# Transformer layer step: attention branches, gated mixing, and a gated feed-forward block

A Trainium2 kernel in Tile, and a series of changes to it. Each change is traced through the code, then its result is given.

The kernel runs one layer over 1,024 prompt rows and 64 sample rows: index scores and key selection, memory attention, a pooled branch, selected attention, an output projection and a SiLU-gated feed-forward. Most matrix products use high and low F32R parts on TensorE; ScalarE, VectorE and GpSimd split operands and normalise, and ScalarE and VectorE evict PSUM. The feed-forward handles 11 pairs of weight blocks with a seven-product scheme: `hidden` (and `direct` for set 0 of pairs 0 and 1) forms each pair's products and stores them to `u_d`, while `down_load`, `down_sums` and `down_store` prepare combined down weights in `s_d`. The last loop reads `u_d`, `s_d` and `w_down` through `down_block`, accumulates over the pairs in eight PSUM banks and adds the result to `yl`. Data dependences on tiles, slot releases and the issue edges of `tc.issue_after` order the work.

## The inputs

The reference program's inputs, by name, type and shape:

~~~text
x_prompt: float32 [1, 1024, 1024]
x_sample: float32 [1, 64, 1024]
mem_prompt: float32 [1, 256, 1024]
cache_a_k: float32 [1, 1, 128, 2, 64]
cache_a_v: float32 [1, 1, 128, 2, 64]
cache_idx_k: float32 [1, 1, 128, 32]
cache_pool: float32 [1, 1, 15, 512]
cache_mem_k: float32 [1, 1, 256, 4, 128]
cache_mem_v: float32 [1, 1, 256, 4, 128]
g_mix: float32 [1, 1024]
w_in: float32 [1, 1024, 5160]
g_qa: float32 [1, 64]
g_ka: float32 [1, 64]
g_kidx: float32 [1, 32]
g_qm: float32 [1, 128]
g_mem: float32 [1, 1024]
w_mem_kv: float32 [1, 1024, 1024]
g_km: float32 [1, 128]
w_pool: float32 [1, 4, 128, 128]
s_pool: float32 [1, 512]
w_oa: float32 [1, 512, 1024]
w_ob: float32 [1, 512, 1024]
w_om: float32 [1, 512, 1024]
w_out: float32 [1, 1024, 1024]
g_ffn: float32 [1, 1024]
w_gate: float32 [1, 1024, 2816]
w_up: float32 [1, 1024, 2816]
w_down: float32 [1, 2816, 1024]
~~~

## The kernel

This version passes the check below. Parts that the changes do not touch are left out, as marked.

~~~python
from contextlib import ExitStack
import concourse.bass as bass
import concourse.tile as tile
from concourse import mybir
from concourse._compat import with_exitstack
from concourse.masks import make_identity
F32 = mybir.dt.float32
F32R = mybir.dt.float32r
AF = mybir.ActivationFunctionType
OP = mybir.AluOpType
AX = mybir.AxisListType
PSUM = bass.MemoryType.PSUM
DRAM = bass.MemoryType.DRAM
D = 1024
KT = D // 128
SEQ = 1024
DEC = 64
PAST = 128
T = SEQ + DEC
NB = 9
TS = [(b * 128, min(128, T - b * 128)) for b in range(NB)]
CH = [(0, 364), (364, 362), (726, 362)]
OCH = [(0, 384), (384, 384), (768, 320)]
SETS = [(0, 512), (512, 576)]
ACH = [(0, 256), (256, 256), (512, 288), (800, 288)]
EPS = 1e-6
HA, HDA = 8, 64
HI, DI = 8, 32
IDX_SCALE = (HI * DI) ** -0.5
NF = 2816 // 128
NP = NF // 2
NEG = -1e30
FPT, FSG = 3, 2
ACT_SEL = (3, 5, 7)
DVE_SEL = (8, 2, 4, 6)
INADM = -3.0e38
F16 = mybir.dt.float16
I32 = mybir.dt.int32
WINDOWS = (2, 4, 8, 16)
@with_exitstack
def encoder_step(ctx: ExitStack, tc: tile.TileContext, a: dict, o: list):
    nc = tc.nc
    V, A, G, PE, SP = nc.vector, nc.scalar, nc.gpsimd, nc.tensor, nc.sync
    const = ctx.enter_context(tc.tile_pool(name="const", bufs=1))
    wp = ctx.enter_context(tc.tile_pool(name="wp", bufs=1))
    wl = ctx.enter_context(tc.tile_pool(name="wl", bufs=1))
    dram = ctx.enter_context(tc.tile_pool(name="dram", bufs=1, space=DRAM))
    ps1_c = tc.tile_pool(name="ps1", bufs=1, space=PSUM)
# ... lines 49 to 51 left out
    ident = const.tile([128, 128], F32, name="ident")
    make_identity(nc, ident)
    ident_r = const.tile([128, 128], F32R, name="ident_r")
    V.tensor_copy(ident_r, ident)
    mone = const.tile([128, 1], F32, name="mone")
    V.memset(mone, -1.0)
    mhalf = const.tile([128, 8], F32, name="mhalf")
    V.memset(mhalf, -0.5)
    def bcast_row(dst, src, off, n):
        SP.dma_start(dst, bass.AP(tensor=src.tensor, offset=src.offset + off, ap=[[0, 128], [1, n]]))
    def col(name, src, n):
        t = const.tile([128, n], F32, name=name)
        SP.dma_start(t, src.rearrange("(c p) -> p c", p=128))
        return t
    def mm(dt=F32):
        return psum[0].tile([128, 512], dt, name="mm", tag="mm", bufs=n_mm[0])
    n_tr = [2]
    def tr(dt=F32):
        return psum[0].tile([128, 1024], dt, name="tr", tag="tr", bufs=n_tr[0])
    def lo_of(lo, src, hi):
        V.tensor_tensor(lo, src, hi.bitcast(F32), op=OP.subtract)
    turn = [0]
    third = [0]
    def round_hi(hi, src):
        turn[0] += 1
        if third[0] and (turn[0] % 2 or third[0] > 1):
            A.copy(hi, src)
        else:
            G.tensor_scalar(hi, src, 1.0, 1.0, op0=OP.mult, op1=OP.mult)
    def split_tiles():
        return [wl.tile([128, 1024], F32R, name=nm, tag=nm, bufs=2) for nm in ("whi", "wlo")]
    def wblock(src, shape, raw=None, hl_=None):
        n = 1
        for s in shape:
# ... lines 86 to 102 left out
    def rstd(r, ss, inv):
        G.tensor_scalar(r, ss, inv, EPS, op0=OP.mult, op1=OP.add)
        G.tensor_tensor(r, r, mhalf[:r.shape[0], :r.shape[1]], op=OP.pow)
# ... lines 106 to 113 left out
    def row_norm(pool, xt, n, g):
        h = pool.tile([128, D], F32, name="h", tag="h", bufs=2)
        ss = pool.tile([128, 1], F32, name="ss", tag="ss", bufs=3)
        A.activation(h[:n], xt[:n], AF.Square, accum_out=ss[:n])
        r = pool.tile([128, 1], F32, name="rs", tag="rs", bufs=3)
# ... lines 119 to 121 left out
    def rope(pool, out, src, n, heads, hd, C, S):
        half = hd // 2
        sz = heads * hd
        t1 = pool.tile([128, 288], F32, name="rope1", tag="rope1", bufs=1)[:n, :sz].rearrange("p (h d) -> p h d", h=heads)
        t2 = pool.tile([128, 288], F32, name="rope2", tag="rope2", bufs=1)[:n, :sz].rearrange("p (h d) -> p h d", h=heads)
# ... lines 127 to 130 left out
    def token_major(w, b, n_out):
        t0, n = TS[b]
        ps = mm()[:n, :n_out]
        matmul3(ps, [(hh[:, k, t0:t0 + n], hl[:, k, t0:t0 + n], w[0][:, k], w[1][:, k]) for k in range(KT)])
        return ps
    def tm_weights(pool, src, n, bufs=1):
        hi = pool.tile([128, KT, n], F32R, name="tmhi", tag="tmhi", bufs=bufs)
        lo = pool.tile([128, KT, n], F32R, name="tmlo", tag="tmlo", bufs=bufs)
        step = 1024 // n
        for k0 in range(0, KT, step):
            k1 = min(KT, k0 + step)
            raw = wp.tile([128, 1024], F32, name="raw", tag="raw", bufs=3)[:, :(k1 - k0) * n]
# ... lines 143 to 147 left out
    def chunks_of(n):
        return [(0, n)] if n <= 512 else [(0, n // 2), (n // 2, n // 2)]
    def bank_view(ps, n):
        c = chunks_of(n)
        return ps.rearrange("p (c x) -> p c x", x=512)[:, :len(c), :c[0][1]]
    def as_view(t, n):
        return t.rearrange("p (c x) -> p c x", x=chunks_of(n)[0][1])
    side_m = dram.tile([KT, 2, 128, T], F32, name="side_m")
    side_a = dram.tile([KT, 2, 128, T], F32, name="side_a")
    gate_b = dram.tile([KT, 128, T], F32, name="gate_b")
    q_a = dram.tile([T, 512], F32, name="q_a")
    q_m = dram.tile([T, 512], F32, name="q_m")
    k_t = dram.tile([128, 2, 2, SEQ + PAST + DEC], F32, name="k_t")
    v_a = dram.tile([T, 128], F32, name="v_a")
    mem_k = dram.tile([256, 512], F32, name="mem_k")
    mem_v = dram.tile([256, 512], F32, name="mem_v")
    def xrows(b):
        return a["x_prompt"][b * 128:(b + 1) * 128] if b < 8 else a["x_sample"]
    def raw_tile():
        return wp.tile([128, 1024], F32, name="raw", tag="raw", bufs=3)
    def head_norm(pool, ps, n, heads, hd, out):
        junk = pool.tile([128, 128], F32, name="hjunk", tag="hjunk", bufs=1)
        ss = pool.tile([128, heads], F32, name="hss", tag="hss", bufs=2)
        for h in range(heads):
            A.activation(junk[:n, :hd], ps[:, h * hd:(h + 1) * hd], AF.Square, accum_out=ss[:n, h:h + 1])
        r = pool.tile([128, heads], F32, name="hr", tag="hr", bufs=2)
# ... lines 174 to 176 left out
    def gate_block(w, xh_, xl_, ps):
        matmul3(ps, [(w[0][:, k], w[1][:, k], xh_[:, k], xl_[:, k]) for k in range(KT)])
    sel_c = tc.tile_pool(name="sel", bufs=1, side="right")
    sel = sel_c.__enter__()
    nkey = [128 * (b + 1) for b in range(8)] + [PAST + DEC]
    score = [sel.tile([128, nkey[b]], F32, name=f"score{b}") for b in range(NB)]
    hpool_c = tc.tile_pool(name="hpool", bufs=1, side="right")
    fil = hpool = hpool_c.__enter__()
    hh = hpool.tile([128, KT, T], F32R, name="hh")
    hl = hpool.tile([128, KT, T], F32R, name="hl")
    def fraw():
        return fil.tile([128, 1024], F32, name="fraw", tag="fraw", bufs=1)
    def fgate(f):
        return wblock(a["w_gates"][f], (KT, 128), fraw())
    def fps(cn):
        return psum[0].tile([128, 512], F32, name="fl", tag="fl", bufs=n_fl[0])[:, :cn]
    def fsig(w, c0, cn):
        ps = fps(cn)
        gate_block(w, hh[:, :, c0:c0 + cn], hl[:, :, c0:c0 + cn], ps)
        sg = fil.tile([128, 384], F32, name="fsg", tag="fsg", bufs=FSG)[:, :cn]
# ... lines 197 to 199 left out
    ip_c = tc.tile_pool(name="idx", bufs=1)
    ip = ip_c.__enter__()
    with tc.tile_pool(name="xphase", bufs=1) as xp:
        gmix = xp.tile([128, D], F32, name="gmix")
        for b in range(NB):
            t0, n = TS[b]
            xt = xp.tile([128, D], F32, name="xt", tag="xt", bufs=2) if b % 2 else raw_tile()
# ... lines 207 to 209 left out
            junk = xp.tile([128, D], F16, name="xjunk", tag="xjunk", bufs=1)
            ss = xp.tile([128, 1], F32, name="ss", tag="ss", bufs=3)
            A.activation(junk[:n], xt[:n], AF.Square, accum_out=ss[:n])
            r = xp.tile([128, 1], F32, name="rs", tag="rs", bufs=3)
# ... lines 214 to 222 left out
    if True:
        cosi = ip.tile([128, NB, DI], F32, name="cosi")
        sini = ip.tile([128, NB, DI], F32, name="sini")
        SP.dma_start(cosi, a["cos_i"].rearrange("(b p) d -> p b d", p=128))
        SP.dma_start(sini, a["sin_i"].rearrange("(b p) d -> p b d", p=128))
        gk = ip.tile([128, DI], F32, name="gk")
        bcast_row(gk, a["g_kidx"], 0, DI)
        w = tm_weights(ip, a["w_idx"], 296)
        kstack = ip.tile([128, SEQ + PAST + DEC], F32R, name="kstack")
        def stack_key(src, n, c0):
            k4 = ip.tile([128, 4, DI], F32R, name="k4", tag="k4", bufs=2)
# ... lines 234 to 239 left out
        ck = ip.tile([128, DI], F32, name="ck")
        SP.dma_start(ck, a["cache_idx_k"])
        stack_key(ck, 128, SEQ)
        def idx_proj(b):
            t0, n = TS[b]
            ps = token_major(w, b, 296)
            junk = ip.tile([128, DI], F32, name="junk", tag="junk", bufs=1)
            ss = ip.tile([128, 1], F32, name="ss", tag="ss", bufs=2)
            A.activation(junk[:n], ps[:, 256:288], AF.Square, accum_out=ss[:n])
            r = ip.tile([128, 1], F32, name="r", tag="r", bufs=2)
            rstd(r[:n], ss[:n], 1.0 / DI)
            qk = ip.tile([128, 9, DI], F32, name="qk", tag="qk", bufs=2)
            A.copy(qk[:n, :8].rearrange("p h d -> p (h d)"), ps[:, :256])
            V.scalar_tensor_tensor(qk[:n, 8], ps[:, 256:288], r[:n], gk[:n], op0=OP.mult, op1=OP.mult)
            wv = ip.tile([128, HI], F32, name="wv", tag="wv", bufs=4)
            A.mul(wv[:n], ps[:, 288:296], IDX_SCALE)
            qr = ip.tile([128, 9, DI], F32, name="qr", tag="qr", bufs=3)
# ... lines 257 to 259 left out
        def idx_trans(b, qr, wv):
# ... lines 261 to 264 left out
            q4 = ip.tile([128, HI, 4, DI], F32R, name="q4", tag="q4", bufs=1)
# ... lines 266 to 269 left out
            qt = ip.tile([128, HI, 128], F32R, name="qt", tag="qt", bufs=2)
# ... lines 271 to 276 left out
        def idx_scores(b, qt, wv):
# ... lines 278 to 280 left out
            for h in range(HI):
                rl = ip.tile([128, 1024], F32, name="rl", tag="rl", bufs=2)
# ... lines 283 to 300 left out
    with tc.tile_pool(name="mem", bufs=1) as mp:
        gmem = mp.tile([128, D], F32, name="gmem")
        bcast_row(gmem, a["g_mem"], 0, D)
        gkm = mp.tile([128, 128], F32, name="gkm")
        bcast_row(gkm, a["g_km"], 0, 128)
        mh = mp.tile([128, KT, 256], F32R, name="mh")
        ml = mp.tile([128, KT, 256], F32R, name="ml")
# ... lines 308 to 312 left out
        for c in range(4):
            w = tm_weights(mp, a["w_mem_kv"][c], 256)
            for i in range(2):
# ... lines 316 to 319 left out
                kv = mp.tile([128, 2, 128], F32, name="kv", tag="kv", bufs=2)
# ... lines 321 to 330 left out
    bp_c = tc.tile_pool(name="bmix", bufs=1)
    bp = bp_c.__enter__()
    bh = bp.tile([128, 4, T], F32R, name="bh")
    bl = bp.tile([128, 4, T], F32R, name="bl")
    if True:
        W0 = 15 + SEQ + 15
        E_ = W0 + DEC
        phl_c = tc.tile_pool(name="phl", bufs=1)
        phl = phl_c.__enter__()
        pwh = phl.tile([128, 4, 128], F32R, name="pwh")
        pwl = phl.tile([128, 4, 128], F32R, name="pwl")
        with tc.tile_pool(name="pool", bufs=1) as pp:
            fix = pp.tile([128, 4, 16], F32, name="fix")
# ... lines 344 to 346 left out
            hc = pp.tile([128, 4, 15], F32, name="hc")
# ... lines 348 to 364 left out
            for g, win in enumerate(WINDOWS):
                wts = [pp.tile([128, 1024], F32R, name=nm, tag=nm, bufs=1) for nm in ("uhi", "ulo")]
                wh, wlo = wblock(a["w_ub"][g], (KT, 128), None, wts)
                e = pp.tile([128, E_], F32, name="e", tag="e", bufs=1)
# ... lines 369 to 377 left out
                if wait:
                    pooled(*wait.pop())
                ps = mm()
                PE.transpose(ps[:15, 0:128], e[:, SEQ:SEQ + 15], ident)
                PE.transpose(ps[:15, 128:256], e[:, E_ - 15:E_], ident)
                tails = pp.tile([16, 2, 128], F32, name="tails", tag="tails", bufs=1)
# ... lines 384 to 387 left out
                while step < win:
                    nxt = pp.tile([128, E_], F32, name="pw", tag="pw", bufs=2)
# ... lines 390 to 394 left out
                ph = phl.tile([128, T], F32R, name="ph", tag="ph", bufs=1)
                pl = phl.tile([128, T], F32R, name="pl", tag="pl", bufs=1)
                for d0, d1, s0 in ((0, SEQ, 15), (SEQ, T, W0)):
                    src = cur[:, s0:s0 + d1 - d0]
                    A.copy(ph[:, d0:d1], src)
                    lo_of(pl[:, d0:d1], src, ph[:, d0:d1])
                wait.append((g, ph, pl))
    with tc.tile_pool(name="qm", bufs=1) as tp:
        for half in range(2):
            w = tm_weights(tp, a["w_qm"][half], 256)
            for b in range(NB):
                if half == 0 and b == 4:
                    pooled(*wait.pop())
                t0, n = TS[b]
                ps = token_major(w, b, 256)
                qn = tp.tile([128, 2, 128], F32, name="qn", tag="qn", bufs=2)
# ... lines 411 to 413 left out
    with tc.tile_pool(name="qa", bufs=1) as qp:
        cosa = qp.tile([128, NB, HDA], F32, name="cosa")
        sina = qp.tile([128, NB, HDA], F32, name="sina")
        def tables(gname, scale=None):
            SP.dma_start(cosa, a["cos_a"].rearrange("(b p) d -> p b d", p=128))
            SP.dma_start(sina, a["sin_a"].rearrange("(b p) d -> p b d", p=128))
            g1 = qp.tile([128, HDA], F32, name="g1", tag="g1", bufs=2)
            g2 = qp.tile([128, HDA], F32, name="g2", tag="g2", bufs=2)
# ... lines 422 to 430 left out
        for half in range(2):
            w = tm_weights(qp, a["w_qa"][half], 256)
            for b in range(NB):
                t0, n = TS[b]
                ps = token_major(w, b, 256)
                qn = qp.tile([128, 4, HDA], F32, name="qn", tag="qn", bufs=2)
                head_norm(qp, ps, n, 4, HDA, qn[:n])
                qr = qp.tile([128, 4, HDA], F32, name="qr", tag="qr", bufs=2)
                rope(qp, qr[:n], qn[:n], n, 4, HDA, cosa[:, b], sina[:, b])
                SP.dma_start(q_a[t0:t0 + n, half * 256:(half + 1) * 256], qr[:n].rearrange("p h d -> p (h d)"))
        def key_split(src, n):
            kd = qp.tile([128, 2, 2, 2, HDA], F32R, name="kd", tag="kd", bufs=2)
# ... lines 443 to 446 left out
        def keys_t(kd, n, c0):
# ... lines 448 to 451 left out
            kt = qp.tile([128, 2, 2, 128], F32R, name="kt", tag="kt", bufs=2)
# ... lines 453 to 459 left out
        for b in range(NB):
            t0, n = TS[b]
            ps = token_major(w, b, 256)
            kn = qp.tile([128, 4, HDA], F32, name="qn", tag="qn", bufs=2)[:, :2]
            head_norm(qp, ps[:, :128], n, 2, HDA, kn[:n])
            kr = qp.tile([128, 4, HDA], F32, name="qr", tag="qr", bufs=2)
# ... lines 466 to 477 left out
    def fill_gate(base, dst, f0=0, f1=KT):
        for f in range(f0, f1):
            w = fgate(base + f)
            for c0, cn in CH:
                SP.dma_start(dst[f, :, c0:c0 + cn], fsig(w, c0, cn))
    def fill_ob():
        for f in range(KT):
            if f % 2 == 0:
                ow = wblock(a["w_ob"][f:f + 2].rearrange("f p k j -> p f k j"), (2, 4, 128), fraw())
            for c0, cn in CH:
                c1 = c0 + cn
                pt = fil.tile([128, 384], F32, name="fpt", tag="fpt", bufs=3)[:, :cn]
# ... lines 490 to 495 left out
    def merge_bufs(src, f, c0, c1):
        t = gp.tile([128, 2, 384], F32, name="gt", tag="gt", bufs=4)[:, :, :c1 - c0]
        SP.dma_start(t, src[f, :, :, c0:c1].rearrange("s p t -> p s t"))
        return t[:, 0], t[:, 1]
# ... lines 500 to 517 left out
    MS = 128 ** -0.5
    if True:
        moh, mol = bh, bl
        gp_c = tc.tile_pool(name="gp", bufs=1)
        gp = gp_c.__enter__()
        with tc.tile_pool(name="matw", bufs=1) as mp:
            def mem_softmax(ps, n):
                pv = ps[:n].rearrange("p (h m) -> p h m", h=2)
                mx = mp.tile([128, 2], F32, name="mx", tag="mx", bufs=3)[:n]
                V.tensor_reduce(mx, pv, axis=AX.X, op=OP.max)
                V.tensor_scalar(mx, mx, -MS, None, op0=OP.mult)
                ex = mp.tile([128, 2, 256], F32, name="ex", tag="ex", bufs=2)[:n]
                sm = mp.tile([128, 2], F32, name="sm", tag="sm", bufs=3)[:n]
# ... lines 531 to 536 left out
            def probs_t(ex, n):
                pt = mm()
                for j in range(4):
                    PE.transpose(pt[:, j * 128:j * 128 + n], ex[:, j // 2, (j % 2) * 128:(j % 2) * 128 + 128], ident[:n, :n])
                return pt.rearrange("p (j t) -> p j t", j=4)[:, :, :n]
# ... lines 542 to 552 left out
            def queries(t0, n, half):
                qn = mp.tile([128, 256], F32, name="qn", tag="qn", bufs=2)[:n]
# ... lines 555 to 559 left out
            for half in range(2):
                hs2 = slice(2 * half, 2 * half + 2)
                pt, vc = mem_tiles(mem_k, mem_v, half)
                kh = mp.tile([128, 512], F32R, name="kh", tag="kh", bufs=1)
                kl = mp.tile([128, 512], F32R, name="kl", tag="kl", bufs=1)
                A.copy(kh, pt)
                lo_of(kl, pt, kh)
                vh = mp.tile([128, 2, 256], F32R, name="vh", tag="vh", bufs=1)
                vl = mp.tile([128, 2, 256], F32R, name="vl", tag="vl", bufs=1)
                A.copy(vh, vc)
                lo_of(vl, vc, vh)
                def query_of(t):
                    ps = queries(t * 128, 128, half)
                    qh = mp.tile([128, 256], F32R, name="qh", tag="qh", bufs=2)
                    ql = mp.tile([128, 256], F32R, name="ql", tag="ql", bufs=2)
# ... lines 575 to 584 left out
                def values_of(t, ex, pp_):
                    i = t % 2
                    if i == 0:
                        pp_[:] = [mp.tile([128, 4, 256], F32R, name="ph", tag="ph", bufs=1),
                                  mp.tile([128, 4, 256], F32R, name="pl", tag="pl", bufs=1)]
# ... lines 590 to 605 left out
                def sample(t):
# ... lines 607 to 611 left out
                    if t == 2:
                        ps = queries(SEQ, 64, half)
                        qs = mp.tile([128, 128], F32, name="qss", tag="qss", bufs=1)
# ... lines 615 to 622 left out
                    if t == 6:
                        pt = probs_t(sm_[3], 64)
                        pT = mp.tile([128, 256], F32, name="pTs", tag="qn", bufs=2).rearrange("p (j t) -> p j t", j=4)
# ... lines 626 to 649 left out
    kv_c = tc.tile_pool(name="kvp", bufs=1)
    kT = kv_c.__enter__().tile([128, 2, 2, SEQ + PAST + DEC], F32R, name="kT")
    def load_keys(c0, c1):
        SP.dma_start(kT[:, :, :, c0:c1].bitcast(F32), k_t[:, :, :, c0:c1])
# ... lines 654 to 657 left out
    def select(tag, tiles, on_act):
        ns = len(tiles)
        def small(name, dt=F32):
            return hpool.tile([128, ns], dt, name=f"{name}_{tag}")
        junk = hpool.tile([128, max(nkey[b] for b in tiles)], F16, name=f"junk_{tag}")
# ... lines 663 to 688 left out
        def signed(b, n, j):
            V.tensor_scalar(score[b][:n], score[b][:n], sgn[:n, j:j + 1], None, op0=OP.mult)
# ... lines 691 to 741 left out
    ramp = hpool.tile([128, 1024], F16, name="ramp")
# ... lines 743 to 747 left out
    ps2_c = tc.tile_pool(name="ps2", bufs=1, space=PSUM)
    psum[0] = ps2_c.__enter__()
    n_mm[0], n_fl[0] = 2, 1
    kv2_c = tc.tile_pool(name="kvp2", bufs=1, side="right")
    kvp = kv2_c.__enter__()
    vb = kvp.tile([128, 10, 2, 2, HDA], F32R, name="vb")
    aoh, aol = bh, bl
    ORDER = (0, 2, 1, 3)
    KEYS_AT = {0: (384, 768), 3: (768, SEQ + PAST + DEC)}
    with tc.tile_pool(name="att", bufs=1, side="right") as ap_:
        def wide(name):
            return ap_.tile([128, 1024], F32, name=name, tag="pr", bufs=11)
# ... lines 760 to 768 left out
        def queries_t(b):
            t0, n = TS[b]
            q = ap_.tile([128, HA, HDA], F32, name="q", tag="q", bufs=2)
# ... lines 772 to 775 left out
            qs = ap_.tile([128, HA, 2, HDA], F32R, name="qs", tag="qs", bufs=1)
# ... lines 777 to 781 left out
            qT = ap_.tile([128, HA, 128], F32R, name="qT", tag="qT", bufs=2)
            A.copy(qT[:, :, :n], ps.rearrange("p (h t) -> p h t", h=HA)[:, :, :n])
            return qT
        def softmax(b, kv, qT):
            n, nk, k0 = TS[b][1], nkey[b], 0 if b < 8 else SEQ
            if True:
                probs = []
                sm = ap_.tile([128, 4], F32, name="sm", tag="sm", bufs=4)[:n]
                for g in ORDER:
                    h = kv * 4 + g
                    if nk > 512:
                        lg = tr()
                    elif g in (0, 1):
                        lp = tr()
                        lg = lp[:, :512]
                    else:
                        lg = lp[:, 512:]
                    for i, (c, cn) in enumerate(chunks_of(nk)):
                        for s in range(2):
                            PE.matmul(lg[:n, i * 512:i * 512 + cn], qT[:, h, :n], kT[:, kv, s, k0 + c:k0 + c + cn],
                                      start=s == 0, stop=s == 1)
                    pr = wide("pr")[:n, :nk]
                    mx = ap_.tile([128, 1], F32, name="mx", tag="mx", bufs=4)[:n]
                    V.tensor_tensor_reduce(as_view(pr, nk), bank_view(lg, nk)[:n], as_view(score[b][:n], nk),
                                           scale=1.0, scalar=3.4e38, op0=OP.add, op1=OP.min, accum_out=mx)
                    A.activation(pr, pr, AF.Exp, bias=mx, scale=-1.0, accum_out=sm[:, len(probs):len(probs) + 1])
                    probs.append(pr)
                G.tensor_tensor(sm, sm, mone[:n].to_broadcast([n, 4]), op=OP.pow)
                for j, pr in enumerate(probs):
                    G.tensor_scalar(pr, pr, sm[:, j:j + 1], 0.5, op0=OP.mult, op1=OP.mult)
                return probs
        def values(b, kv, probs):
            t0, n = TS[b]
            nk = nkey[b]
            blocks = [(j * 128, 128, j) for j in range(nk // 128)] if b < 8 else [(0, 128, 8), (128, 64, 9)]
            if True:
                acc = psum[0].tile([128, 512], F32, name="acc", tag="acc", bufs=1)[:, :4 * n]
                nj = len(blocks)
                for ji, (c, cn, vi) in enumerate(blocks):
                    pt = mm() if rest or ji % 3 != 2 else fps(512)
                    for i in range(4):
                        PE.transpose(pt[:cn, i * n:(i + 1) * n], probs[i][:, c:c + cn], ident[:n, :n])
                    ph = ap_.tile([128, 512], F32R, name="ph", tag="ph", bufs=3)[:cn, :4 * n]
                    pl = ap_.tile([128, 512], F32R, name="pl", tag="pl", bufs=3)[:cn, :4 * n]
                    A.copy(ph, pt[:cn, :4 * n])
                    lo_of(pl, pt[:cn, :4 * n], ph)
                    vv = vb[:cn, vi, kv].rearrange("p s d -> p (s d)")
                    for i, r in enumerate((ph, pl)):
                        PE.matmul(acc, vv, r, start=ji == 0 and i == 0, stop=ji == nj - 1 and i == 1)
                ot = ap_.tile([128, 2, 256], F32, name="ot", tag="ot", bufs=1)[:, :, :2 * n]
                A.copy(ot[0:64, 0], acc[64:128, :2 * n])
                A.copy(ot[64:128, 0], acc[0:64, 2 * n:])
                V.tensor_tensor(ot[0:64, 1], acc[0:64, :2 * n], ot[0:64, 0], op=OP.add)
                V.tensor_tensor(ot[64:128, 1], acc[64:128, 2 * n:], ot[64:128, 0], op=OP.add)
                av = ot[:, 1].rearrange("p (c t) -> p c t", c=2)
                cs = slice(kv * 2, kv * 2 + 2)
                A.copy(aoh[:, cs, t0:t0 + n], av)
                lo_of(aol[:, cs, t0:t0 + n], av, aoh[:, cs, t0:t0 + n])
        todo = None
        for i in range(3):
            fill_om(*rest.pop(0), other=i % 3 > 0)
        def fill(upto, n=0):
            while rest and (n > 0 or rest[0][1] <= upto):
                fill_om(*rest.pop(0))
                n -= 1
        for b in (2,0,1,3,8,4,5,6,7):
            qT = queries_t(b)
            for kv in range(2):
                probs = softmax(b, kv, qT)
                if todo:
                    fill(todo[0] // 3 if todo[0] < 8 else 2)
                    values(*todo)
                todo = (b, kv, probs)
                fill(-1, 1)
        values(*todo)
    kv2_c.__exit__(None, None, None)
    kv_c.__exit__(None, None, None)
# ... lines 859 to 861 left out
    yp_c = tc.tile_pool(name="yp", bufs=1, side="right")
    yp = yp_c.__enter__()
    ys = [None, yp.tile([128, KT, SETS[1][1]], F32, name="y1")]
    y_d = dram.tile([KT, 128, T], F32, name="y_d")
    mix_c, mixed = [], []
    for i in (1, 0):
        if i == 0:
            y0_c = tc.tile_pool(name="y0p", bufs=1, side="right")
            y0p = y0_c.__enter__()
            ys[0] = y0p.tile([128, KT, SETS[0][1]], F32, name="y0")
        mix_c.append(tc.tile_pool(name=f"mix{i}", bufs=1, side="right"))
        mix = mix_c[-1].__enter__()
        mixed.insert(0, [mix.tile([128, KT, SETS[i][1]], F32R, name=f"x{nm}{i}") for nm in "hl"])
    ps3_c = tc.tile_pool(name="ps3", bufs=1, space=PSUM)
    psum[0] = ctx.enter_context(ps3_c)
    n_mm[0] = 8
    for k in range(KT):
        for i, (t0, n) in enumerate(SETS):
            SP.dma_start(ys[i][:, k], a["x_t"][k][:, t0:t0 + n])
    gp_c.__exit__(None, None, None)
    row_c = tc.tile_pool(name="row", bufs=1)
    row = row_c.__enter__()
    for f in range(KT):
        sides = row.tile([128, 2, T], F32, name="side", tag="side", bufs=3)
# ... lines 886 to 901 left out
    ones = yp.tile([128, 128], F32, name="ones")
    V.memset(ones, 1.0)
    def halves(i):
        t0, n = SETS[i]
        return [(t0, n // 2), (t0 + n // 2, n // 2)]
    def out_proj(i, between={}):
        t0, n = SETS[i]
        sq = y0p.tile([128, 576], F32, name="sq", tag="sq", bufs=2)
        y = ys[i]
        for f in range(KT):
            if f in between:
                between[f]()
            wo = wblock(a["w_out"][f], (KT, 128))
            for c0, cn in ([(t0, n)] if n <= 512 else halves(i)):
                c1, d0, d1 = c0 + cn, c0 - t0, c0 - t0 + cn
                ps = mm()[:, :cn]
                gate_block(wo, mixed[i][0][:, :, d0:d1], mixed[i][1][:, :, d0:d1], ps)
                V.tensor_tensor(y[:, f, d0:d1], ps, y[:, f, d0:d1], op=OP.add)
                SP.dma_start(y_d[f, :, c0:c1], y[:, f, d0:d1])
                if f == 0:
                    A.activation(sq[:, d0:d1], y[:, f, d0:d1], AF.Square)
                else:
                    s2 = y0p.tile([128, 576], F32, name="s2", tag="s2", bufs=1)[:, d0:d1]
                    A.activation(s2, y[:, f, d0:d1], AF.Square)
                    G.tensor_tensor(sq[:, d0:d1], sq[:, d0:d1], s2, op=OP.add)
        return sq
    def norm_stat(i, sq):
        n = SETS[i][1]
        starts = [min(s, n - 128) for s in range(0, n, 128)]
        pc = mm()[:, :5]
        for j, s in enumerate(starts):
            PE.matmul(pc[:, j:j + 1], sq[:, s:s + 128], ones[:, :1], start=True, stop=True)
        r = yp.tile([128, 5], F32, name="rn", tag="rn", bufs=2)[:, :len(starts)]
        V.tensor_scalar(r, pc[:, :len(starts)], 1.0 / D, EPS, op0=OP.mult, op1=OP.add)
        G.tensor_tensor(r, r, mhalf[:, :len(starts)], op=OP.pow)
        dgs = [yp.tile([128, 128], F32, name="dg", tag="dg", bufs=5) for s in starts]
        for j, dg in enumerate(dgs):
            V.tensor_scalar(dg, ident, r[:, j:j + 1], None, op0=OP.mult)
        return dgs, starts
    def norm_rows(i, dgs, starts):
        n = SETS[i][1]
        rb = yp.tile([128, 576], F32, name="rb", tag="rb", bufs=1)
        for c0 in range(0, n, 512):
            ps = mm()
            js = [j for j in range(len(starts)) if c0 <= j * 128 < c0 + 512]
            for j in js:
                s = j * 128
                w = min(128, n - s)
                PE.matmul(ps[:, s - c0:s - c0 + w], ones, dgs[j][:, 128 - w:], start=True, stop=True)
            c1 = min(c0 + 512, n)
            A.copy(rb[:, c0:c1], ps[:, :c1 - c0])
        return rb
    def combos(pool, i):
        h = SETS[i][1] // 2
        return [[pool.tile([128, 4, h], F32R, name=f"{nm}{q}") for q in range(7)] for nm in ("hi", "lo")]
    def block_sums(i, k, rb, H, sums, b12_hl=None):
        n = SETS[i][1]
        h = n // 2
        hb = [fa.tile([128, 1024], F32, name="fr", tag="fr", bufs=2) for e in range(2)]
        for e in range(2):
            kk = k + 4 * e
            V.scalar_tensor_tensor(hb[e][:, :n], ys[i][:, kk], gffn_c[:, kk:kk + 1], rb[:, :n], op0=OP.mult, op1=OP.mult)
        b11, b12, b21, b22 = hb[0][:, :h], hb[0][:, h:n], hb[1][:, :h], hb[1][:, h:n]
        t1, t2, t3, t4 = [t[:, :h] for t in sums]
        for q, x, z, op, y_ in ((0, b11, None, None, None), (4, t1, b12, OP.subtract, b11), (2, b22, None, None, None),
                                (5, t2, b22, OP.subtract, t1), (6, t3, b22, OP.subtract, b12),
                                (1, b21, None, None, None), (3, t4, b21, OP.subtract, t2)):
            if op:
                (G if q == 6 else V).tensor_tensor(x, z, y_, op=op)
            A.copy(H[0][q][:, k], x)
            lo_of(H[1][q][:, k], x, H[0][q][:, k])
        if b12_hl:
            A.copy(b12_hl[0][:, k], b12)
            lo_of(b12_hl[1][:, k], b12, b12_hl[0][:, k])
    def pair_product(name, p, sets, outs, finish, loaded=None):
        raws = []
        for e in range(2):
            raw = raw_tile() if (name == "w_up") == (p >= EARLY) else fa.tile([128, 1024], F32, name="fr", tag="fr", bufs=2)
            ld = SP.dma_start(raw.rearrange("p (k j) -> p k j", k=KT), a[name][p + e * NP])
            raws.append(raw)
        if loaded:
            loaded(ld.ins)
        a11, a12 = raws[0][:, :512], raws[0][:, 512:]
        a21, a22 = raws[1][:, :512], raws[1][:, 512:]
        def wsum(eng, x, op, z):
            t = fa.tile([128, 512], F32, name="ws", tag="ws", bufs=4)
            eng.tensor_tensor(t, x, z, op=op)
            return t
        def product(dst, w, q, start, stop, then):
            if turn2[0] % 2 == 0:
                pair_w[:] = split_tiles()
            c = slice(512 * (turn2[0] % 2), 512 * (turn2[0] % 2) + 512)
            turn2[0] += 1
            wh, wlo = [t[:, c] for t in pair_w]
            A.copy(wh, w)
            lo_of(wlo, w, wh)
            wh, wlo = [t.rearrange("p (k j) -> p k j", k=4) for t in (wh, wlo)]
            for i in sets:
                j = 0
                for k in range(4):
                    x, z = HH[i][0][q][:, k], HH[i][1][q][:, k]
                    for l, r in ((wh[:, k], x), (wh[:, k], z), (wlo[:, k], x)):
                        PE.matmul(dst[i], l, r, start=start and j == 0, stop=stop and j == 11, skip_group_check=True)
                        j += 1
                then(i)
        def banks():
            return {i: mm()[:, :SETS[i][1] // 2] for i in sets}
        t11 = {i: outs[i][:, 0, 0] for i in sets}
        t12 = {i: outs[i][:, 0, 1] for i in sets}
        t21 = {i: outs[i][:, 1, 0] for i in sets}
        t22 = {i: outs[i][:, 1, 1] for i in sets}
        chain, side, one = banks(), banks(), banks()
        def add(t, ps):
            return lambda i: V.tensor_tensor(t[i], ps[i], t[i], op=OP.add)
        product(chain, a11, 0, True, False, lambda i: A.copy(t11[i], chain[i]))
        s1 = wsum(V, a21, OP.add, a22)
        product(side, s1, 4, True, False, lambda i: A.copy(t22[i], side[i]))
        s2 = wsum(V, s1, OP.subtract, a11)
        product(chain, s2, 5, False, False, lambda i: A.copy(t12[i], chain[i]))
        s4 = wsum(V, a12, OP.subtract, s2)
        product(side, s4, 2, False, True, add(t12, side))
        s3 = wsum(G, a11, OP.subtract, a21)
        product(chain, s3, 6, False, False, add(t22, chain))
        product(one, a12, 1, True, True, add(t11, one))
        product(chain, a22, 3, False, True, lambda i: finish(i, t21[i], chain[i]))
    def keep_u(i, p, u, t):
        c0, c1 = UC[i], UC[i + 1]
        b11, b12, b21, b22 = u[:, 0, 0], u[:, 0, 1], u[:, 1, 0], u[:, 1, 1]
        for q, x, y_ in ((4, b12, b11), (5, b22, t[:, 1]), (6, b22, b12), (3, b21, t[:, 2])):
            V.tensor_tensor(t[:, q - 3], x, y_, op=OP.subtract)
        def store():
            SP.dma_start(u_d[p][0, :, c0:c1], b11)
            SP.dma_start(u_d[p][1:3, :, c0:c1].rearrange("q p t -> p q t"), u[:, 1])
            SP.dma_start(u_d[p][3:7, :, c0:c1].rearrange("q p t -> p q t"), t)
        return store
    def down_load(p):
        pool, tag, n = ((dn, "ud", T), (b12_p, "b12", 1024))[p % 2 == 0]
        rs = [pool.tile([128, n], F32, name="dr", tag=tag, bufs=2)[:, :1024] for e in range(2)]
        for e, r in enumerate(rs):
            SP.dma_start(r.rearrange("p (f j) -> p f j", f=KT), a["w_down"][2 * p + e])
        return rs
    def down_sums(r0, r1):
        a11, a21, a12, a22 = r0[:, :512], r0[:, 512:], r1[:, :512], r1[:, 512:]
        V.tensor_tensor(a11, a11, a21, op=OP.subtract)
        V.tensor_tensor(a21, a21, a22, op=OP.add)
        V.tensor_tensor(a22, a22, a11, op=OP.subtract)
        V.tensor_tensor(a12, a12, a22, op=OP.subtract)
    def down_store(p, rs):
        for e, r in enumerate(rs):
            SP.dma_start(s_d[p][e], r)
    def direct(p, between={}):
        n = SETS[0][1]
        h = n // 2
        blocks = [[(HH[0][0][q], HH[0][1][q]) if q is not None else b12_hl for q in qs] for qs in ((0, 1), (None, 2))]
        g = fu.tile([128, 2, n], F32, name="tg", tag="tg", bufs=2)
        for name in ("w_gate", "w_up"):
            for e in range(2):
                if (name, e) in between:
                    between[name, e]()
                w = wblock(a[name][p + e * NP], (KT, 128))
                for c in range(2):
                    ps = mm()[:, :h]
                    matmul3(ps, [(w[0][:, k], w[1][:, k], blocks[c][k // 4][0][:, k % 4], blocks[c][k // 4][1][:, k % 4])
                                 for k in range(KT)])
                    t = g[:, e, c * h:c * h + h]
                    if name == "w_gate":
                        A.activation(t, ps, AF.Silu)
                    else:
                        V.tensor_tensor(t, ps, t, op=OP.mult)
        gv = g.rearrange("p e (c t) -> p e c t", c=2)
        keep_u(0, p, gv, fu.tile([128, 4, h], F32, name="tt", tag="tt", bufs=1))()
    def hidden(p, sets):
        def out(i, nm, bufs):
            h = SETS[i][1] // 2
            return fu.tile([128, 2, 2, h], F32, name=f"{nm}{i}", tag=f"{nm}{i}", bufs=bufs)
        g = {i: out(i, "tg", 2) for i in sets}
        def gate_last(i, t, ps):
            A.activation(t, ps, AF.Silu)
            A.activation(g[i][:, 0], g[i][:, 0], AF.Silu)
            A.activation(g[i][:, 1, 1], g[i][:, 1, 1], AF.Silu)
        got = []
        def loaded(ins):
            for f in later:
                f()
            with tc.issue_after(ins):
                got.extend((s, down_load(s)) for s in SUMS_AT.get(p, ()))
        pair_product("w_gate", p, sets, g, gate_last, loaded)
        later.clear()
        if p == NP - 1:
            for s, rs in got:
                down_sums(*rs)
        for args in sums_of:
            down_store(*args)
        sums_of.clear()
        v = {i: out(i, "tu", 1) for i in sets}
        def up_last(i, t, ps):
            gi, vi = g[i], v[i]
            V.tensor_tensor(gi[:, 0], vi[:, 0], gi[:, 0], op=OP.mult)
            V.tensor_tensor(gi[:, 1, 0], ps, gi[:, 1, 0], op=OP.mult)
            V.tensor_tensor(gi[:, 1, 1], vi[:, 1, 1], gi[:, 1, 1], op=OP.mult)
            later.append(keep_u(i, p, gi, vi.rearrange("p e c t -> p (e c) t")))
        pair_product("w_up", p, sets, v, up_last)
        if p < NP - 1:
            for s, rs in got:
                down_sums(*rs)
        sums_of.extend(got)
    EARLY = 2
    turn2, pair_w = [0], []
    later, sums_of = [], []
    SUMS_AT = {2: (0, 1), 3: (2,), 4: (3,), 5: (4, 5), 6: (6,), 7: (7,), 8: (8,), 9: (9,), 10: (10,)}
    UC = (0, SETS[0][1] // 2, T // 2)
    u_d = [dram.tile([7, 128, T // 2], F32, name=f"u{p}") for p in range(NP)]
    s_d = [dram.tile([2, 128, 1024], F32, name=f"s{p}") for p in range(NP)]
    sq0 = out_proj(0)
    mix_c[1].__exit__(None, None, None)
    hp0_c = tc.tile_pool(name="h0", bufs=1)
    HH = [combos(hp0_c.__enter__(), 0)]
    fa_c = tc.tile_pool(name="fa", bufs=1)
    fa = fa_c.__enter__()
    b12_c = tc.tile_pool(name="b12", bufs=1)
    b12_p = b12_c.__enter__()
    b12_hl = [b12_p.tile([128, 4, 256], F32R, name=f"b12{nm}", tag="b12", bufs=2) for nm in "hl"]
    def first_sums():
        rb = norm_rows(0, *st.pop())
        for k in range(4):
            sums = [fa.tile([128, 512], F32, name="ws", tag="ws", bufs=4) for _ in range(2)]
            block_sums(0, k, rb, HH[0], [t[:, e * 256:e * 256 + 256] for t in sums for e in range(2)], b12_hl)
    st = []
    sq1 = out_proj(1, {1: lambda: st.append(norm_stat(0, sq0)), 2: first_sums})
    st.append(norm_stat(1, sq1))
    y0_c.__exit__(None, None, None)
    mix_c[0].__exit__(None, None, None)
    hp1_c = tc.tile_pool(name="h1", bufs=1)
    HH.append(combos(hp1_c.__enter__(), 1))
    third[0] = 2
    fu_c = tc.tile_pool(name="fu0", bufs=1, side="right")
    fu = fu_c.__enter__()
    def second_sums(k, rb):
        block_sums(1, k, rb, HH[1], [fa.tile([128, 512], F32, name="ws", tag="ws", bufs=4) for e in range(4)])
    rbs = []
    direct(0, {("w_gate", 1): lambda: rbs.append(norm_rows(1, *st.pop())),
               ("w_up", 0): lambda: second_sums(0, rbs[0]), ("w_up", 1): lambda: second_sums(1, rbs[0])})
    direct(1, {("w_gate", 0): lambda: second_sums(2, rbs[0]), ("w_gate", 1): lambda: second_sums(3, rbs[0])})
    fu_c.__exit__(None, None, None)
    yp_c.__exit__(None, None, None)
    dn_c = tc.tile_pool(name="dn", bufs=1, side="right")
    dn = dn_c.__enter__()
    fu_c = tc.tile_pool(name="fu", bufs=1, side="right")
    fu = fu_c.__enter__()
    for p in range(EARLY):
        hidden(p, (1,))
    for p in range(EARLY, NP):
        hidden(p, (0, 1))
    fu_c.__exit__(None, None, None)
    late_c, late = None, None
    last_ld = []
    def down_block(q, p):
        early = late is None
        if early:
            raw, uf = raw_tile()[:, :512], fa.tile([128, 1024], F32, name="fr", tag="fr", bufs=2)[:, :T // 2]
            wh, wlo = [t[:, :512] for t in split_tiles()]
            ud = dn.tile([128, T], F32R, name="ud", tag="ud", bufs=2)
            uh, ul = ud[:, :T // 2], ud[:, T // 2:]
        else:
            raw = late.tile([128, 512], F32, name="raw2", tag="raw2", bufs=8)
            uf = late.tile([128, T // 2], F32, name="uf", tag="uf", bufs=8)
            wh, wlo = [late.tile([128, 512], F32R, name=nm, tag=nm, bufs=8) for nm in ("wh2", "wl2")]
            uh, ul = [late.tile([128, T // 2], F32R, name=nm, tag=nm, bufs=8) for nm in ("uh2", "ul2")]
        last_ld[:] = [SP.dma_start(uf, u_d[p][q]).ins]
        if q in (0, 1, 3):
            f0 = 4 if q == 3 else 0
            SP.dma_start(raw.rearrange("p (f j) -> p f j", f=4), a["w_down"][2 * p + (q > 0)][:, f0:f0 + 4])
        else:
            e, h = {6: (0, 0), 4: (0, 1), 2: (1, 0), 5: (1, 1)}[q]
            SP.dma_start(raw, s_d[p][e, :, h * 512:h * 512 + 512])
        A.copy(wh, raw)
        lo_of(wlo, raw, wh)
        A.copy(uh, uf)
        lo_of(ul, uf, uh)
        return wh, wlo, uh, ul
    def down_mm(acc, ops, f, i, start, stop):
        wh, wlo, uh, ul = ops
        fs, cs = slice(f * 128, f * 128 + 128), slice(UC[i], UC[i + 1])
        for j, (l, r) in enumerate(((wh, uh), (wh, ul), (wlo, uh))):
            PE.matmul(acc[f, i], l[:, fs], r[:, cs], start=start and j == 0, stop=stop and j == 2, skip_group_check=True)
    FI = [(f, i) for f in range(4) for i in range(2)]
    acc = None
    Y_AT = {4: (1, 1), 2: (0, 1), 1: (0, 0), 0: (1, 0)}
    for q, first_, last_, fh, c, done in ((4, True, False, 1, 1, False), (2, False, True, 0, 1, False), (1, True, True, 0, 0, False),
                                          (0, True, False, 0, 0, True), (5, False, False, 0, 1, True),
                                          (6, False, False, 1, 1, True), (3, False, True, 1, 0, True)):
        if first_:
            acc = {fi: mm()[:, :SETS[fi[1]][1] // 2] for fi in FI}
        def evict(f, i):
            s0 = SETS[i][0] + c * (SETS[i][1] // 2)
            y = yl[:, 4 * fh + f, s0:s0 + SETS[i][1] // 2]
            V.tensor_tensor(y, acc[f, i], y, op=OP.add)
            if done:
                SP.dma_start(o[0][4 * fh + f, :, s0:s0 + SETS[i][1] // 2], y)
        together = NP if q != 3 else 3
        held = []
        for p in range(NP):
            if q == 4 and p == 2:
                for c_ in (hp1_c, b12_c, fa_c, hp0_c):
                    c_.__exit__(None, None, None)
                late_c = tc.tile_pool(name="late", bufs=1)
                late = late_c.__enter__()
            ops = down_block(q, p)
            if q == 4 and p == 3:
                for f in later:
                    f()
                for args in sums_of:
                    down_store(*args)
                yl = late.tile([128, KT, T], F32, name="yl")
            if q in Y_AT and p >= 3:
                f, i = FI[p - 3]
                f, c0 = f + 4 * Y_AT[q][0], SETS[i][0] + Y_AT[q][1] * (SETS[i][1] // 2)
                with tc.issue_after(last_ld[0]):
                    SP.dma_start(yl[:, f, c0:c0 + SETS[i][1] // 2], y_d[f, :, c0:c0 + SETS[i][1] // 2])
            if p < together:
                for f, i in FI:
                    down_mm(acc, ops, f, i, first_ and p == 0, last_ and p == NP - 1)
            else:
                held.append(ops)
        for f, i in FI:
            for j, ops in enumerate(held):
                down_mm(acc, ops, f, i, False, last_ and j == len(held) - 1)
            evict(f, i)
    for c in (late_c, dn_c):
        c.__exit__(None, None, None)
_OUTS = [(1, 1024, 1024), (1, 64, 1024), (1, 1, 1024, 2, 64), (1, 1, 1024, 2, 64), (1, 1, 1024, 32), (1, 1, 15, 512),
         (1, 1, 256, 4, 128), (1, 1, 256, 4, 128), (1, 1, 64, 2, 64), (1, 1, 64, 2, 64), (1, 1, 64, 32), (1, 1, 15, 512)]
_FLAT = [(KT, 128, T), None, (1024, 128), (1024, 128), (1024, 32), (15, 512),
# ... lines 1235 to 1241 left out
def kernel(**inputs):
# ... lines 1243 to 1246 left out
    def cols(w, n):
        k, m = w.shape
        return w.reshape(k // 128, 128, m // n, n).transpose(2, 1, 0, 3)
# ... lines 1250 to 1275 left out
    for name, v in arr.items():
        v = np.ascontiguousarray(v)
        arrays[f"in_{name}_dram"] = v
        aps[name] = nc.dram_tensor(f"in_{name}_dram", v.shape, mybir.dt.from_np(v.dtype), kind="ExternalInput").ap()
    outs = [nc.dram_tensor(f"out_{i}_dram", s, F32, kind="ExternalOutput").ap() if s else None for i, s in enumerate(_FLAT)]
# ... lines 1281 to 1287 left out
~~~

## The check

Each version is built for the chip and then run in the instruction-level simulator with its race detector on. The run must end, and the outputs must be finite and agree with the reference within bounds. A version can fail by a data race (a PSUM bank conflict among them), a semaphore race, a deadlock, NaN or inf, wrong values, a read of memory that it has not written, or a refusal by the build. The simulator fills memory that was never written with NaN and refuses most reads of bytes that still belong to an earlier tile. Tile gives a tile its slot at its first write; tiles of one tag take their slots in the order in which the code first writes them, while other ready work may be reordered; a deadlock over slots is found when the kernel is built.

## Change 1, to the kernel above

~~~diff
--- before.py
+++ after.py
@@ -1104,8 +1104,12 @@
         if p < NP - 1:
             for s, rs in got:
                 down_sums(*rs)
-        sums_of.extend(got)
+            sums_of.extend(got)
+        else:
+            for args in got:
+                down_store(*args)
     EARLY = 2
+    PAIRS = (2, 3, 4, 0, 5, 6, 1, 7, 8, 9, 10)
     turn2, pair_w = [0], []
     later, sums_of = [], []
     SUMS_AT = {2: (0, 1), 3: (2,), 4: (3,), 5: (4, 5), 6: (6,), 7: (7,), 8: (8,), 9: (9,), 10: (10,)}
@@ -1148,10 +1152,8 @@
     dn = dn_c.__enter__()
     fu_c = tc.tile_pool(name="fu", bufs=1, side="right")
     fu = fu_c.__enter__()
-    for p in range(EARLY):
-        hidden(p, (1,))
-    for p in range(EARLY, NP):
-        hidden(p, (0, 1))
+    for p in PAIRS:
+        hidden(p, (1,) if p < EARLY else (0, 1))
     fu_c.__exit__(None, None, None)
     late_c, late = None, None
     last_ld = []
~~~

The change runs the pairs in the order of `PAIRS`, with the two single-set pairs among the others, and stores the last `down_sums` results at the end of `hidden`. Two things are to be checked: whether every `raw` and `fr` slot reused around pairs 0 and 1 is freed by work that does not wait on its new load, and whether `s_d[10]` receives finished sums before `down_block` reads it.

`raw` has three slots and `fr` two. For `p >= EARLY` the `w_gate` blocks load into `fr` and the `w_up` blocks into `raw`; for pairs 0 and 1 this flips. So pair 4's `w_up` and pair 0's `w_gate` both take two `raw` slots, and pair 0's `w_up` and pair 5's `w_gate` both take two `fr` slots; pairs 6, 1 and 7 repeat this. The last readers of a reused slot are the earlier product's `wsum`, `A.copy` and `lo_of`, written before the new load and reading nothing that it writes. The load waits for them, and they do not wait for it.

`SUMS_AT[10]` loads entry 10 into two `b12` tiles during pair 10's `w_gate`. Its `down_sums` runs before `w_up`, and the new `else` branch issues two `down_store` DMAs that depend on those VectorE results. Entry 9 was stored and `sums_of` cleared in the same call, so the list is empty afterwards. The first reader of `s_d[10]` is `down_block(4, 10)`, later in the code and dependent on the store whose bytes it reads.

Verdict: it passes the check.

Result: the version passed the check.

## Change 2, on top of change 1

~~~diff
--- before.py
+++ after.py
@@ -976,7 +976,7 @@
     def pair_product(name, p, sets, outs, finish, loaded=None):
         raws = []
         for e in range(2):
-            raw = raw_tile() if (name == "w_up") == (p >= EARLY) else fa.tile([128, 1024], F32, name="fr", tag="fr", bufs=2)
+            raw = raw_tile() if name == "w_up" else fa.tile([128, 1024], F32, name="fr", tag="fr", bufs=2)
             ld = SP.dma_start(raw.rearrange("p (k j) -> p k j", k=KT), a[name][p + e * NP])
             raws.append(raw)
         if loaded:
@@ -1069,7 +1069,7 @@
                     else:
                         V.tensor_tensor(t, ps, t, op=OP.mult)
         gv = g.rearrange("p e (c t) -> p e c t", c=2)
-        keep_u(0, p, gv, fu.tile([128, 4, h], F32, name="tt", tag="tt", bufs=1))()
+        keep_u(0, p, gv, raw_tile().rearrange("p (q t) -> p q t", q=4))()
     def hidden(p, sets):
         def out(i, nm, bufs):
             h = SETS[i][1] // 2
@@ -1080,12 +1080,15 @@
             A.activation(g[i][:, 0], g[i][:, 0], AF.Silu)
             A.activation(g[i][:, 1, 1], g[i][:, 1, 1], AF.Silu)
         got = []
-        def loaded(ins):
+        def sums_loads(ins):
+            with tc.issue_after(ins):
+                got.extend((s, down_load(s)) for s in SUMS_AT.get(p, ()))
+        def stores(ins):
             for f in later:
                 f()
-            with tc.issue_after(ins):
-                got.extend((s, down_load(s)) for s in SUMS_AT.get(p, ()))
-        pair_product("w_gate", p, sets, g, gate_last, loaded)
+            if p == NP - 1:
+                sums_loads(ins)
+        pair_product("w_gate", p, sets, g, gate_last, stores)
         later.clear()
         if p == NP - 1:
             for s, rs in got:
@@ -1100,14 +1103,11 @@
             V.tensor_tensor(gi[:, 1, 0], ps, gi[:, 1, 0], op=OP.mult)
             V.tensor_tensor(gi[:, 1, 1], vi[:, 1, 1], gi[:, 1, 1], op=OP.mult)
             later.append(keep_u(i, p, gi, vi.rearrange("p e c t -> p (e c) t")))
-        pair_product("w_up", p, sets, v, up_last)
+        pair_product("w_up", p, sets, v, up_last, sums_loads if p < NP - 1 else None)
         if p < NP - 1:
             for s, rs in got:
                 down_sums(*rs)
-            sums_of.extend(got)
-        else:
-            for args in got:
-                down_store(*args)
+        sums_of.extend(got)
     EARLY = 2
     PAIRS = (2, 3, 4, 0, 5, 6, 1, 7, 8, 9, 10)
     turn2, pair_w = [0], []
@@ -1125,13 +1125,15 @@
     b12_c = tc.tile_pool(name="b12", bufs=1)
     b12_p = b12_c.__enter__()
     b12_hl = [b12_p.tile([128, 4, 256], F32R, name=f"b12{nm}", tag="b12", bufs=2) for nm in "hl"]
-    def first_sums():
-        rb = norm_rows(0, *st.pop())
-        for k in range(4):
-            sums = [fa.tile([128, 512], F32, name="ws", tag="ws", bufs=4) for _ in range(2)]
-            block_sums(0, k, rb, HH[0], [t[:, e * 256:e * 256 + 256] for t in sums for e in range(2)], b12_hl)
-    st = []
-    sq1 = out_proj(1, {1: lambda: st.append(norm_stat(0, sq0)), 2: first_sums})
+    def first_sums(k, rb):
+        sums = [fa.tile([128, 512], F32, name="ws", tag="ws", bufs=4) for _ in range(2)]
+        block_sums(0, k, rb, HH[0], [t[:, e * 256:e * 256 + 256] for t in sums for e in range(2)], b12_hl)
+    def first_rows():
+        rb0.append(norm_rows(0, *st.pop()))
+        first_sums(0, *rb0)
+    st, rb0 = [], []
+    sq1 = out_proj(1, {1: lambda: st.append(norm_stat(0, sq0)), 2: first_rows, 3: lambda: first_sums(1, *rb0),
+                       4: lambda: first_sums(2, *rb0), 5: lambda: first_sums(3, *rb0)})
     st.append(norm_stat(1, sq1))
     y0_c.__exit__(None, None, None)
     mix_c[0].__exit__(None, None, None)
@@ -1209,17 +1211,19 @@
                 late_c = tc.tile_pool(name="late", bufs=1)
                 late = late_c.__enter__()
             ops = down_block(q, p)
-            if q == 4 and p == 3:
-                for f in later:
-                    f()
-                for args in sums_of:
-                    down_store(*args)
+            if q == 4 and p == 2:
                 yl = late.tile([128, KT, T], F32, name="yl")
-            if q in Y_AT and p >= 3:
-                f, i = FI[p - 3]
-                f, c0 = f + 4 * Y_AT[q][0], SETS[i][0] + Y_AT[q][1] * (SETS[i][1] // 2)
+            if q == 4 and p == 5:
                 with tc.issue_after(last_ld[0]):
-                    SP.dma_start(yl[:, f, c0:c0 + SETS[i][1] // 2], y_d[f, :, c0:c0 + SETS[i][1] // 2])
+                    for f in later:
+                        f()
+                    for args in sums_of:
+                        down_store(*args)
+            if q in Y_AT:
+                for f, i in FI[max(0, 2 * p - 12 if q == 4 and p < 9 else p - 3):max(0, 2 * p - 10 if q == 4 and p < 9 else p - 2)]:
+                    f, c0 = f + 4 * Y_AT[q][0], SETS[i][0] + Y_AT[q][1] * (SETS[i][1] // 2)
+                    with tc.issue_after(last_ld[0]):
+                        SP.dma_start(yl[:, f, c0:c0 + SETS[i][1] // 2], y_d[f, :, c0:c0 + SETS[i][1] // 2])
             if p < together:
                 for f, i in FI:
                     down_mm(acc, ops, f, i, first_ and p == 0, last_ and p == NP - 1)
~~~

The change moves most `down_load` calls to the `w_up` products, spreads `first_sums` over four `out_proj` steps, and issues the last `u_d` and `s_d` stores after a later `uf` load. Two things are to be checked: whether each `dr` slot is stored to `s_d` before its next load, and whether no `late` load ahead of the final stores needs bytes those stores still read.

Even entries load into the two `b12` slots, odd ones into the two `ud` slots. Pair 2's `w_up` loads 0 and 1; pair 3 stores them after `w_gate`, before its own `w_up` loads 2. Entries 2, 4, 6 and 8 are stored in pairs 4, 6, 1 and 9, ahead of the loads of 4, 6, 8 and 10; 1, 3, 5 and 7 are stored in pairs 3, 0, 6 and 8, ahead of 3, 5, 7 and 9.

Entry 10 stays in `sums_of`. Its `down_store` stands at `q == 4 and p == 5` under `tc.issue_after(last_ld[0])`, so both stores follow pair 5's `uf` load on SP. `late` takes over the range of `h0`, `fa`, `b12` and `h1`: 57,344 + 16,384 + 8,192 + 64,512 bytes per partition. Its own tags need 136,192, so it spans `b12`, at 73,728 to 81,920.

The `uf` load waits for `late` to receive its range; that range waits for entry 10's tiles to be released; their release waits for `down_store`; `down_store` waits for the `uf` load. None of the four can go first.

Verdict: it deadlocks.

Result: the version deadlocked.

~~~text
DeadlockException: Deadlock detected!
  line 1287, in kernel: with tile.TileContext(nc, schedule_with_timeline_sim=True) as tc:
~~~

## Change 3, on top of change 1

~~~diff
--- before.py
+++ after.py
@@ -976,7 +976,7 @@
     def pair_product(name, p, sets, outs, finish, loaded=None):
         raws = []
         for e in range(2):
-            raw = raw_tile() if (name == "w_up") == (p >= EARLY) else fa.tile([128, 1024], F32, name="fr", tag="fr", bufs=2)
+            raw = raw_tile() if name == "w_up" else fa.tile([128, 1024], F32, name="fr", tag="fr", bufs=2)
             ld = SP.dma_start(raw.rearrange("p (k j) -> p k j", k=KT), a[name][p + e * NP])
             raws.append(raw)
         if loaded:
@@ -1069,7 +1069,7 @@
                     else:
                         V.tensor_tensor(t, ps, t, op=OP.mult)
         gv = g.rearrange("p e (c t) -> p e c t", c=2)
-        keep_u(0, p, gv, fu.tile([128, 4, h], F32, name="tt", tag="tt", bufs=1))()
+        keep_u(0, p, gv, raw_tile().rearrange("p (q t) -> p q t", q=4))()
     def hidden(p, sets):
         def out(i, nm, bufs):
             h = SETS[i][1] // 2
@@ -1080,12 +1080,15 @@
             A.activation(g[i][:, 0], g[i][:, 0], AF.Silu)
             A.activation(g[i][:, 1, 1], g[i][:, 1, 1], AF.Silu)
         got = []
-        def loaded(ins):
+        def sums_loads(ins):
+            with tc.issue_after(ins):
+                got.extend((s, down_load(s)) for s in SUMS_AT.get(p, ()))
+        def stores(ins):
             for f in later:
                 f()
-            with tc.issue_after(ins):
-                got.extend((s, down_load(s)) for s in SUMS_AT.get(p, ()))
-        pair_product("w_gate", p, sets, g, gate_last, loaded)
+            if p == NP - 1:
+                sums_loads(ins)
+        pair_product("w_gate", p, sets, g, gate_last, stores)
         later.clear()
         if p == NP - 1:
             for s, rs in got:
@@ -1125,13 +1128,15 @@
     b12_c = tc.tile_pool(name="b12", bufs=1)
     b12_p = b12_c.__enter__()
     b12_hl = [b12_p.tile([128, 4, 256], F32R, name=f"b12{nm}", tag="b12", bufs=2) for nm in "hl"]
-    def first_sums():
-        rb = norm_rows(0, *st.pop())
-        for k in range(4):
-            sums = [fa.tile([128, 512], F32, name="ws", tag="ws", bufs=4) for _ in range(2)]
-            block_sums(0, k, rb, HH[0], [t[:, e * 256:e * 256 + 256] for t in sums for e in range(2)], b12_hl)
-    st = []
-    sq1 = out_proj(1, {1: lambda: st.append(norm_stat(0, sq0)), 2: first_sums})
+    def first_sums(k, rb):
+        sums = [fa.tile([128, 512], F32, name="ws", tag="ws", bufs=4) for _ in range(2)]
+        block_sums(0, k, rb, HH[0], [t[:, e * 256:e * 256 + 256] for t in sums for e in range(2)], b12_hl)
+    def first_rows():
+        rb0.append(norm_rows(0, *st.pop()))
+        first_sums(0, *rb0)
+    st, rb0 = [], []
+    sq1 = out_proj(1, {1: lambda: st.append(norm_stat(0, sq0)), 2: first_rows, 3: lambda: first_sums(1, *rb0),
+                       4: lambda: first_sums(2, *rb0), 5: lambda: first_sums(3, *rb0)})
     st.append(norm_stat(1, sq1))
     y0_c.__exit__(None, None, None)
     mix_c[0].__exit__(None, None, None)
@@ -1209,17 +1214,17 @@
                 late_c = tc.tile_pool(name="late", bufs=1)
                 late = late_c.__enter__()
             ops = down_block(q, p)
-            if q == 4 and p == 3:
-                for f in later:
-                    f()
-                for args in sums_of:
-                    down_store(*args)
+            if q == 4 and p == 2:
                 yl = late.tile([128, KT, T], F32, name="yl")
-            if q in Y_AT and p >= 3:
-                f, i = FI[p - 3]
-                f, c0 = f + 4 * Y_AT[q][0], SETS[i][0] + Y_AT[q][1] * (SETS[i][1] // 2)
+            if q == 4 and p == 5:
                 with tc.issue_after(last_ld[0]):
-                    SP.dma_start(yl[:, f, c0:c0 + SETS[i][1] // 2], y_d[f, :, c0:c0 + SETS[i][1] // 2])
+                    for f in later:
+                        f()
+            if q in Y_AT:
+                for f, i in FI[max(0, 2 * p - 12 if q == 4 and p < 9 else p - 3):max(0, 2 * p - 10 if q == 4 and p < 9 else p - 2)]:
+                    f, c0 = f + 4 * Y_AT[q][0], SETS[i][0] + Y_AT[q][1] * (SETS[i][1] // 2)
+                    with tc.issue_after(last_ld[0]):
+                        SP.dma_start(yl[:, f, c0:c0 + SETS[i][1] // 2], y_d[f, :, c0:c0 + SETS[i][1] // 2])
             if p < together:
                 for f, i in FI:
                     down_mm(acc, ops, f, i, first_ and p == 0, last_ and p == NP - 1)
~~~

The change splits `loaded` into `stores` and `sums_loads`, spreads `first_sums` over four `out_proj` steps, and moves the last `u_d` stores and the `yl` loads. Two things are to be checked: whether the last `u_d` stores can run without waiting on `late` tiles that need their source bytes, and whether every `s_d` entry that `down_block` reads has been written by a `down_store`.

The last `u_d` stores read pair 10's `tg` and `tu` tiles in `fu`, a pool with `side="right"`. `late` is a left pool laid where `h0`, `fa`, `b12` and `h1` stood beside `fu`. It needs 136,192 bytes per partition against their 146,432, so it does not reach `fu`. The edge to pair 5's `uf` load therefore only sets an issue order, and `u_d[10]` is stored before `down_block(4, 10)` reads it.

`down_load` is called from `sums_loads`, and `stores` calls that under `if p == NP - 1`. The other product is `pair_product("w_up", p, sets, v, up_last)`, whose `loaded` is `None`. For the ten pairs 0 to 9 `got` stays `[]`: `down_sums` runs over nothing and `sums_of` gains nothing. Pair 10 alone fills `got`, and its `else` branch stores `s_d[10]`.

So `s_d[0]` to `s_d[9]` receive no write. The down phase opens with `q` = 4 and `p` = 0, where `down_block` copies `s_d[0][0, :, 512:1024]` into `raw`: never-written memory, which the simulator fills with NaN.

Verdict: it produces NaN or inf.

Result: the version produced NaN or inf.

~~~text
NonfiniteError: s0_11284 has 65536 nan elements, 100%
~~~

## Change 4, on top of change 1

~~~diff
--- before.py
+++ after.py
@@ -976,7 +976,7 @@
     def pair_product(name, p, sets, outs, finish, loaded=None):
         raws = []
         for e in range(2):
-            raw = raw_tile() if (name == "w_up") == (p >= EARLY) else fa.tile([128, 1024], F32, name="fr", tag="fr", bufs=2)
+            raw = raw_tile() if name == "w_up" else fa.tile([128, 1024], F32, name="fr", tag="fr", bufs=2)
             ld = SP.dma_start(raw.rearrange("p (k j) -> p k j", k=KT), a[name][p + e * NP])
             raws.append(raw)
         if loaded:
@@ -1069,7 +1069,7 @@
                     else:
                         V.tensor_tensor(t, ps, t, op=OP.mult)
         gv = g.rearrange("p e (c t) -> p e c t", c=2)
-        keep_u(0, p, gv, fu.tile([128, 4, h], F32, name="tt", tag="tt", bufs=1))()
+        keep_u(0, p, gv, raw_tile().rearrange("p (q t) -> p q t", q=4))()
     def hidden(p, sets):
         def out(i, nm, bufs):
             h = SETS[i][1] // 2
@@ -1080,12 +1080,15 @@
             A.activation(g[i][:, 0], g[i][:, 0], AF.Silu)
             A.activation(g[i][:, 1, 1], g[i][:, 1, 1], AF.Silu)
         got = []
-        def loaded(ins):
+        def sums_loads(ins):
+            with tc.issue_after(ins):
+                got.extend((s, down_load(s)) for s in SUMS_AT.get(p, ()))
+        def stores(ins):
             for f in later:
                 f()
-            with tc.issue_after(ins):
-                got.extend((s, down_load(s)) for s in SUMS_AT.get(p, ()))
-        pair_product("w_gate", p, sets, g, gate_last, loaded)
+            if p == NP - 1:
+                sums_loads(ins)
+        pair_product("w_gate", p, sets, g, gate_last, stores)
         later.clear()
         if p == NP - 1:
             for s, rs in got:
@@ -1100,14 +1103,11 @@
             V.tensor_tensor(gi[:, 1, 0], ps, gi[:, 1, 0], op=OP.mult)
             V.tensor_tensor(gi[:, 1, 1], vi[:, 1, 1], gi[:, 1, 1], op=OP.mult)
             later.append(keep_u(i, p, gi, vi.rearrange("p e c t -> p (e c) t")))
-        pair_product("w_up", p, sets, v, up_last)
+        pair_product("w_up", p, sets, v, up_last, sums_loads if p < NP - 1 else None)
         if p < NP - 1:
             for s, rs in got:
                 down_sums(*rs)
-            sums_of.extend(got)
-        else:
-            for args in got:
-                down_store(*args)
+        sums_of.extend(got)
     EARLY = 2
     PAIRS = (2, 3, 4, 0, 5, 6, 1, 7, 8, 9, 10)
     turn2, pair_w = [0], []
@@ -1125,13 +1125,15 @@
     b12_c = tc.tile_pool(name="b12", bufs=1)
     b12_p = b12_c.__enter__()
     b12_hl = [b12_p.tile([128, 4, 256], F32R, name=f"b12{nm}", tag="b12", bufs=2) for nm in "hl"]
-    def first_sums():
-        rb = norm_rows(0, *st.pop())
-        for k in range(4):
-            sums = [fa.tile([128, 512], F32, name="ws", tag="ws", bufs=4) for _ in range(2)]
-            block_sums(0, k, rb, HH[0], [t[:, e * 256:e * 256 + 256] for t in sums for e in range(2)], b12_hl)
-    st = []
-    sq1 = out_proj(1, {1: lambda: st.append(norm_stat(0, sq0)), 2: first_sums})
+    def first_sums(k, rb):
+        sums = [fa.tile([128, 512], F32, name="ws", tag="ws", bufs=4) for _ in range(2)]
+        block_sums(0, k, rb, HH[0], [t[:, e * 256:e * 256 + 256] for t in sums for e in range(2)], b12_hl)
+    def first_rows():
+        rb0.append(norm_rows(0, *st.pop()))
+        first_sums(0, *rb0)
+    st, rb0 = [], []
+    sq1 = out_proj(1, {1: lambda: st.append(norm_stat(0, sq0)), 2: first_rows, 3: lambda: first_sums(1, *rb0),
+                       4: lambda: first_sums(2, *rb0), 5: lambda: first_sums(3, *rb0)})
     st.append(norm_stat(1, sq1))
     y0_c.__exit__(None, None, None)
     mix_c[0].__exit__(None, None, None)
@@ -1209,17 +1211,17 @@
                 late_c = tc.tile_pool(name="late", bufs=1)
                 late = late_c.__enter__()
             ops = down_block(q, p)
-            if q == 4 and p == 3:
-                for f in later:
-                    f()
-                for args in sums_of:
-                    down_store(*args)
+            if q == 4 and p == 2:
                 yl = late.tile([128, KT, T], F32, name="yl")
-            if q in Y_AT and p >= 3:
-                f, i = FI[p - 3]
-                f, c0 = f + 4 * Y_AT[q][0], SETS[i][0] + Y_AT[q][1] * (SETS[i][1] // 2)
+            if q == 4 and p == 5:
                 with tc.issue_after(last_ld[0]):
-                    SP.dma_start(yl[:, f, c0:c0 + SETS[i][1] // 2], y_d[f, :, c0:c0 + SETS[i][1] // 2])
+                    for f in later:
+                        f()
+            if q in Y_AT:
+                for f, i in FI[max(0, 2 * p - 12 if q == 4 and p < 9 else p - 3):max(0, 2 * p - 10 if q == 4 and p < 9 else p - 2)]:
+                    f, c0 = f + 4 * Y_AT[q][0], SETS[i][0] + Y_AT[q][1] * (SETS[i][1] // 2)
+                    with tc.issue_after(last_ld[0]):
+                        SP.dma_start(yl[:, f, c0:c0 + SETS[i][1] // 2], y_d[f, :, c0:c0 + SETS[i][1] // 2])
             if p < together:
                 for f, i in FI:
                     down_mm(acc, ops, f, i, first_ and p == 0, last_ and p == NP - 1)
~~~

The change moves most `down_load` calls to the `w_up` products, appends every pair's sums to `sums_of`, spreads `first_sums` over `out_proj`, and rearranges the stores and `yl` loads of the down phase. Two things are to be checked: whether every entry of `sums_of` reaches a `down_store` before `down_block` reads its `s_d`, and whether `rb` and `ys[0]` stay intact until the last `first_sums` has read them.

A pair's `got` is appended to `sums_of` at the end of `hidden`, and the `down_store` loop over `sums_of` runs in the following call, between `w_gate` and `w_up`. Ten entries get there: 0 and 1 are stored in pair 3, and so on to 9, stored in pair 10. Entry 10 is loaded in pair 10's `w_gate`, summed, and appended after that loop has already run and cleared. Pair 10 ends `PAIRS`. The diff replaces the `else` branch that stored it by the plain `sums_of.extend(got)`, and at `q == 4 and p == 5` it keeps `for f in later:` while deleting the `sums_of` loop. Entry 10's sums stay in `b12`.

`rb` has one slot; its next tile comes from `norm_rows(1, ...)` in `direct`, after all four `first_sums` in the code, and waits for their reads. `out_proj(1)` writes `ys[1]`, and `y0_c` exits after step 5, so `ys[0]` holds.

With `q` = 4, pairs 0 to 9 read written entries. `down_block(4, 10)` then reads `s_d[10][0, :, 512:1024]`, which was never written and so holds the simulator's NaN.

Verdict: it produces NaN or inf.

Result: the version produced NaN or inf.

~~~text
NonfiniteError: s10_11294 has 65536 nan elements, 100%
~~~
